# Rescheduling in layer 0, at the end of both routing stages and at the start of the expert stage: output-weight splits, GLA copies, table and level making, first low halves, PE warm-up count

A Trainium2 kernel in raw Bass, reviewed for correctness before it was run.

## The reference

~~~python
import jax, jax.numpy as jnp
from jax import lax
import numpy as np
D_MODEL = 1024
BATCH = 1
SEQ = 1024
DEPTH = 2
ML_HEADS = 4
ML_DK = 64
ML_DV = 128
ML_CHUNK = 64
CONV_K = 4
GLA_HEADS = 4
GLA_DK = 64
GLA_DV = 128
GLA_CHUNK = 64
GLA_LOWRANK = 16
GLA_TAU = 16.0
ML_QK_W = ML_HEADS * ML_DK
ML_V_W = ML_HEADS * ML_DV
GLA_QK_W = GLA_HEADS * GLA_DK
GLA_V_W = GLA_HEADS * GLA_DV
AB_SPLITS = (2 * ML_QK_W, ML_V_W, ML_V_W, ML_HEADS, ML_HEADS, GLA_QK_W, GLA_QK_W, GLA_V_W, GLA_V_W, GLA_LOWRANK)
AB_IN = sum(AB_SPLITS)
AB_OUT = ML_V_W + GLA_V_W
SWA_Q_HEADS = 16
SWA_KV_HEADS = 2
SWA_HEAD_DIM = 64
SWA_GROUP = SWA_Q_HEADS // SWA_KV_HEADS
WINDOW = 128
ROT_DIM = SWA_HEAD_DIM // 4
ROPE_THETA = 500000.0
QKV_W = (SWA_Q_HEADS + 2 * SWA_KV_HEADS) * SWA_HEAD_DIM
N_GROUPS = 4
EXPERTS_PER_GROUP = 8
N_EXPERTS = N_GROUPS * EXPERTS_PER_GROUP
TOP_K = 2
D_FF_EXPERT = 512
MOE_BLOCK = 128
EPS = 1e-6
kernel_name = "hybrid_mlstm_gla_swa_hmoe"
F32 = jnp.float32
def rmsnorm(x, g):
    x32 = x.astype(F32)
    y = x32 * lax.rsqrt(jnp.mean(x32 * x32, axis=-1, keepdims=True) + EPS)
    return (y * g.astype(F32)).astype(x.dtype)
def causal_depthwise_conv(x, w, b):
    y = lax.conv_general_dilated(x, w[:, None, :], window_strides=(1,), padding=[(CONV_K - 1, 0)],
                                 dimension_numbers=('NWC', 'WIO', 'NWC'), feature_group_count=x.shape[-1])
    return y + b
def to_chunks(t, size):
    b, s, h, d = t.shape
    return t.reshape(b, s // size, size, h, d).transpose(0, 3, 1, 2, 4)
def from_chunks(t):
    b, h, nc, l, d = t.shape
    return t.transpose(0, 2, 3, 1, 4).reshape(b, nc * l, h, d)
def mlstm_chunkwise(q, k, v, i_pre, f_pre):
    L = ML_CHUNK
    q = to_chunks(q.astype(F32), L)
    k = to_chunks(k.astype(F32), L) * (ML_DK ** -0.5)
    v = to_chunks(v.astype(F32), L)
    ig = to_chunks(i_pre.astype(F32)[..., None], L)[..., 0]
    logf = jax.nn.log_sigmoid(to_chunks(f_pre.astype(F32)[..., None], L)[..., 0])
    bcum = jnp.cumsum(logf, axis=-1)
    g = bcum[..., -1]
    a = g[..., None] - bcum + ig
    a_max = jnp.max(a, axis=-1)
    wa = jnp.exp(a - a_max[..., None])
    c_chunk = jnp.einsum('bhcs,bhcsk,bhcsv->bhckv', wa, k, v)
    n_chunk = jnp.einsum('bhcs,bhcsk->bhck', wa, k)
    def step(carry, xs):
        c_st, n_st, m_st = carry
        cc, nc, am, gc = xs
        m_new = jnp.maximum(gc + m_st, am)
        s_old = jnp.exp(gc + m_st - m_new)
        s_in = jnp.exp(am - m_new)
        c_new = s_old[..., None, None] * c_st + s_in[..., None, None] * cc
        n_new = s_old[..., None] * n_st + s_in[..., None] * nc
        return (c_new, n_new, m_new), (c_st, n_st, m_st)
    bsz, nh, _, _, dk = k.shape
    dv = v.shape[-1]
    init = (jnp.zeros((bsz, nh, dk, dv), F32), jnp.zeros((bsz, nh, dk), F32), jnp.full((bsz, nh), -jnp.inf, F32))
    mv = lambda t: jnp.moveaxis(t, 2, 0)
    _, (c_prev, n_prev, m_prev) = lax.scan(step, init, (mv(c_chunk), mv(n_chunk), mv(a_max), mv(g)))
    c_prev = jnp.moveaxis(c_prev, 0, 2)
    n_prev = jnp.moveaxis(n_prev, 0, 2)
    m_prev = jnp.moveaxis(m_prev, 0, 2)
    causal = jnp.tril(jnp.ones((L, L), dtype=bool))
    d_log = jnp.where(causal, bcum[..., :, None] - bcum[..., None, :] + ig[..., None, :], -jnp.inf)
    inter_log = bcum + m_prev[..., None]
    m_t = jnp.maximum(inter_log, jnp.max(d_log, axis=-1))
    s_inter = jnp.exp(inter_log - m_t)
    qk = jnp.einsum('bhctk,bhcsk->bhcts', q, k) * jnp.exp(d_log - m_t[..., None])
    num = s_inter[..., None] * jnp.einsum('bhctk,bhckv->bhctv', q, c_prev) + jnp.einsum('bhcts,bhcsv->bhctv', qk, v)
    den = s_inter * jnp.einsum('bhctk,bhck->bhct', q, n_prev) + jnp.sum(qk, axis=-1)
    h = num / jnp.maximum(jnp.abs(den), jnp.exp(-m_t))[..., None]
    return from_chunks(h)
def gla_chunkwise(q, k, v, log_alpha):
    L = GLA_CHUNK
    q = to_chunks(q.astype(F32), L)
    k = to_chunks(k.astype(F32), L) * (GLA_DK ** -0.5)
    v = to_chunks(v.astype(F32), L)
    bcum = jnp.cumsum(to_chunks(log_alpha.astype(F32), L), axis=3)
    g = bcum[..., -1, :]
    q_dec = q * jnp.exp(bcum)
    k_inv = k * jnp.exp(-bcum)
    k_end = k * jnp.exp(g[..., None, :] - bcum)
    s_chunk = jnp.einsum('bhcsk,bhcsv->bhckv', k_end, v)
    def step(s, xs):
        sc, gc = xs
        return jnp.exp(gc)[..., None] * s + sc, s
    bsz, nh, _, _, dk = k.shape
    dv = v.shape[-1]
    mv = lambda t: jnp.moveaxis(t, 2, 0)
    _, s_prev = lax.scan(step, jnp.zeros((bsz, nh, dk, dv), F32), (mv(s_chunk), mv(g)))
    s_prev = jnp.moveaxis(s_prev, 0, 2)
    causal = jnp.tril(jnp.ones((L, L), dtype=bool))
    att = jnp.where(causal, jnp.einsum('bhctk,bhcsk->bhcts', q_dec, k_inv), 0.0)
    o = jnp.einsum('bhctk,bhckv->bhctv', q_dec, s_prev) + jnp.einsum('bhcts,bhcsv->bhctv', att, v)
    return from_chunks(o)
def mlstm_gla_mixer(u, w_in, conv_w, conv_b, ig_b, fg_b, ml_norm, lr_up, gate_b, gla_norm, w_out):
    bsz, s, _ = u.shape
    idx = np.cumsum(AB_SPLITS)[:-1].tolist()
    (ml_qk, ml_v, ml_o, ml_i, ml_f, gq, gk, gv, gg, glr) = jnp.split(u @ w_in, idx, axis=-1)
    ml_qk = jax.nn.silu(causal_depthwise_conv(ml_qk, conv_w, conv_b))
    ml_q, ml_k = jnp.split(ml_qk, 2, axis=-1)
    ml_h = mlstm_chunkwise(ml_q.reshape(bsz, s, ML_HEADS, ML_DK), ml_k.reshape(bsz, s, ML_HEADS, ML_DK),
                           ml_v.reshape(bsz, s, ML_HEADS, ML_DV), ml_i + ig_b, ml_f + fg_b)
    mu = jnp.mean(ml_h, axis=-1, keepdims=True)
    ml_h = (ml_h - mu) * lax.rsqrt(jnp.mean(jnp.square(ml_h - mu), axis=-1, keepdims=True) + EPS)
    ml_out = ml_h.reshape(bsz, s, ML_V_W) * ml_norm.astype(F32) * jax.nn.sigmoid(ml_o.astype(F32))
    log_alpha = jax.nn.log_sigmoid((glr @ lr_up + gate_b).astype(F32)) / GLA_TAU
    gla_h = gla_chunkwise(gq.reshape(bsz, s, GLA_HEADS, GLA_DK), gk.reshape(bsz, s, GLA_HEADS, GLA_DK),
                          gv.reshape(bsz, s, GLA_HEADS, GLA_DV), log_alpha.reshape(bsz, s, GLA_HEADS, GLA_DK))
    gla_h = gla_h * lax.rsqrt(jnp.mean(gla_h * gla_h, axis=-1, keepdims=True) + EPS)
    gla_out = gla_h.reshape(bsz, s, GLA_V_W) * gla_norm.astype(F32) * jax.nn.silu(gg.astype(F32))
    y = jnp.concatenate([ml_out, gla_out], axis=-1).astype(u.dtype)
    return y @ w_out
def partial_rotary(t, cos, sin):
    half = ROT_DIM // 2
    t1 = t[..., :half].astype(F32)
    t2 = t[..., half:ROT_DIM].astype(F32)
    rot = jnp.concatenate([t1 * cos - t2 * sin, t2 * cos + t1 * sin], axis=-1).astype(t.dtype)
    return jnp.concatenate([rot, t[..., ROT_DIM:]], axis=-1)
def swa_sink_attention(u, positions, w_qkv, b_qkv, sinks, w_o, b_o):
    bsz, s, _ = u.shape
    q, k, v = jnp.split(u @ w_qkv + b_qkv, [SWA_Q_HEADS * SWA_HEAD_DIM, (SWA_Q_HEADS + SWA_KV_HEADS) * SWA_HEAD_DIM], axis=-1)
    q = q.reshape(bsz, s, SWA_Q_HEADS, SWA_HEAD_DIM)
    k = k.reshape(bsz, s, SWA_KV_HEADS, SWA_HEAD_DIM)
    v = v.reshape(bsz, s, SWA_KV_HEADS, SWA_HEAD_DIM)
    inv_freq = ROPE_THETA ** (-jnp.arange(0, ROT_DIM, 2, dtype=F32) / ROT_DIM)
    ang = positions.astype(F32)[..., None] * inv_freq
    cos, sin = jnp.cos(ang)[:, :, None, :], jnp.sin(ang)[:, :, None, :]
    q = partial_rotary(q, cos, sin)
    k = partial_rotary(k, cos, sin)
    nb = s // WINDOW
    qb = q.reshape(bsz, nb, WINDOW, SWA_KV_HEADS, SWA_GROUP, SWA_HEAD_DIM)
    kb = k.reshape(bsz, nb, WINDOW, SWA_KV_HEADS, SWA_HEAD_DIM)
    vb = v.reshape(bsz, nb, WINDOW, SWA_KV_HEADS, SWA_HEAD_DIM)
    prev = lambda t: jnp.concatenate([jnp.zeros_like(t[:, :1]), t[:, :-1]], axis=1)
    kk = jnp.concatenate([prev(kb), kb], axis=2)
    vv = jnp.concatenate([prev(vb), vb], axis=2)
    scores = jnp.einsum('bnqhgd,bnkhd->bnhgqk', qb, kk, preferred_element_type=F32) * (SWA_HEAD_DIM ** -0.5)
    qi = jnp.arange(WINDOW)[:, None] + WINDOW
    kj = jnp.arange(2 * WINDOW)[None, :]
    rel = qi - kj
    valid = ((rel >= 0) & (rel < WINDOW))[None] & ((jnp.arange(nb)[:, None, None] > 0) | (kj[None] >= WINDOW))
    scores = jnp.where(valid[None, :, None, None], scores, -jnp.inf)
    sink = sinks.astype(F32).reshape(SWA_KV_HEADS, SWA_GROUP)[None, None, :, :, None]
    m = jnp.maximum(jnp.max(scores, axis=-1), sink)
    p = jnp.exp(scores - m[..., None])
    denom = jnp.sum(p, axis=-1) + jnp.exp(sink - m)
    o = jnp.einsum('bnhgqk,bnkhd->bnhgqd', p, vv.astype(F32)) / denom[..., None]
    o = o.transpose(0, 1, 4, 2, 3, 5).reshape(bsz, s, SWA_Q_HEADS * SWA_HEAD_DIM).astype(u.dtype)
    return o @ w_o + b_o
def hierarchical_moe(u, wg, bg, we, be, w_gate, w_up, w_down):
    bsz, s, d = u.shape
    t = bsz * s
    xt = u.reshape(t, d)
    g_probs = jax.nn.softmax((xt @ wg).astype(F32) + bg.astype(F32), axis=-1)
    g_p, g_idx = lax.top_k(g_probs, 1)
    e_logits = ((xt @ we).astype(F32) + be.astype(F32)).reshape(t, N_GROUPS, EXPERTS_PER_GROUP)
    e_in_group = jnp.take_along_axis(e_logits, g_idx[:, :, None], axis=1)[:, 0]
    top_l, top_i = lax.top_k(e_in_group, TOP_K)
    gates = g_p * jax.nn.softmax(top_l, axis=-1)
    expert_ids = g_idx * EXPERTS_PER_GROUP + top_i
    n_assign = t * TOP_K
    n_blocks = (n_assign + MOE_BLOCK - 1) // MOE_BLOCK + N_EXPERTS
    n_pad = n_blocks * MOE_BLOCK
    flat_e = expert_ids.reshape(-1)
    flat_tok = jnp.repeat(jnp.arange(t, dtype=jnp.int32), TOP_K)
    flat_w = gates.reshape(-1)
    order = jnp.argsort(flat_e)
    e_sorted = flat_e[order]
    counts = jnp.bincount(flat_e, length=N_EXPERTS)
    padded = (counts + MOE_BLOCK - 1) // MOE_BLOCK * MOE_BLOCK
    pad_end = jnp.cumsum(padded)
    pad_start = pad_end - padded
    start = jnp.cumsum(counts) - counts
    dest = pad_start[e_sorted] + jnp.arange(n_assign, dtype=jnp.int32) - start[e_sorted]
    tok_buf = jnp.zeros((n_pad,), jnp.int32).at[dest].set(flat_tok[order])
    w_buf = jnp.zeros((n_pad,), F32).at[dest].set(flat_w[order])
    block_expert = jnp.minimum(jnp.searchsorted(pad_end, jnp.arange(n_blocks, dtype=jnp.int32) * MOE_BLOCK, side='right'), N_EXPERTS - 1)
    x_buf = xt[tok_buf].reshape(n_blocks, MOE_BLOCK, d)
    def expert_block(args):
        xb, e = args
        return (jax.nn.silu(xb @ w_gate[e]) * (xb @ w_up[e])) @ w_down[e]
    y_buf = lax.map(expert_block, (x_buf, block_expert)).reshape(n_pad, d)
    out = jnp.zeros((t, d), F32).at[tok_buf].add(y_buf.astype(F32) * w_buf[:, None])
    return out.astype(u.dtype).reshape(bsz, s, d)
def setup_inputs(seed: int = 0) -> dict:
    key = jax.random.key(seed)
    ks = jax.random.split(key, 32)
    n_even = (DEPTH + 1) // 2
    n_odd = DEPTH // 2
    nrm = lambda k, shape, scale: jax.random.normal(k, shape, F32) * scale
    gain = lambda k, shape: 1.0 + 0.02 * jax.random.normal(k, shape, F32)
    offset = jax.random.randint(ks[1], (BATCH, 1), 0, 4096, dtype=jnp.int32)
    positions = offset + jnp.arange(SEQ, dtype=jnp.int32)[None, :]
    fgate_b = jnp.linspace(3.0, 6.0, ML_HEADS, dtype=F32)[None, :] + 0.1 * jax.random.normal(ks[9], (n_even, ML_HEADS), F32)
    return {
        "x": nrm(ks[0], (BATCH, SEQ, D_MODEL), 1.0),
        "positions": positions,
        "mix_norm": gain(ks[2], (DEPTH, D_MODEL)),
        "ffn_norm": gain(ks[3], (DEPTH, D_MODEL)),
        "final_norm": gain(ks[4], (D_MODEL,)),
        "ab_w_in": nrm(ks[5], (n_even, D_MODEL, AB_IN), D_MODEL ** -0.5),
        "ab_conv_w": nrm(ks[6], (n_even, CONV_K, 2 * ML_QK_W), CONV_K ** -0.5),
        "ab_conv_b": nrm(ks[7], (n_even, 2 * ML_QK_W), 0.02),
        "ml_igate_b": nrm(ks[8], (n_even, ML_HEADS), 0.1),
        "ml_fgate_b": fgate_b,
        "ml_head_norm": gain(ks[10], (n_even, ML_V_W)),
        "gla_w_lr_up": nrm(ks[11], (n_even, GLA_LOWRANK, GLA_QK_W), GLA_LOWRANK ** -0.5),
        "gla_gate_b": nrm(ks[12], (n_even, GLA_QK_W), 0.1),
        "gla_head_norm": gain(ks[13], (n_even, GLA_V_W)),
        "ab_w_out": nrm(ks[14], (n_even, AB_OUT, D_MODEL), AB_OUT ** -0.5),
        "swa_w_qkv": nrm(ks[15], (n_odd, D_MODEL, QKV_W), D_MODEL ** -0.5),
        "swa_b_qkv": nrm(ks[16], (n_odd, QKV_W), 0.02),
        "swa_sinks": nrm(ks[17], (n_odd, SWA_Q_HEADS), 0.5),
        "swa_w_o": nrm(ks[18], (n_odd, SWA_Q_HEADS * SWA_HEAD_DIM, D_MODEL), (SWA_Q_HEADS * SWA_HEAD_DIM) ** -0.5),
        "swa_b_o": nrm(ks[19], (n_odd, D_MODEL), 0.02),
        "router_group_w": nrm(ks[20], (DEPTH, D_MODEL, N_GROUPS), D_MODEL ** -0.5),
        "router_group_b": nrm(ks[21], (DEPTH, N_GROUPS), 0.01),
        "router_expert_w": nrm(ks[22], (DEPTH, D_MODEL, N_EXPERTS), D_MODEL ** -0.5),
        "router_expert_b": nrm(ks[23], (DEPTH, N_EXPERTS), 0.01),
        "expert_w_gate": nrm(ks[24], (DEPTH, N_EXPERTS, D_MODEL, D_FF_EXPERT), D_MODEL ** -0.5),
        "expert_w_up": nrm(ks[25], (DEPTH, N_EXPERTS, D_MODEL, D_FF_EXPERT), D_MODEL ** -0.5),
        "expert_w_down": nrm(ks[26], (DEPTH, N_EXPERTS, D_FF_EXPERT, D_MODEL), D_FF_EXPERT ** -0.5),
    }
def reference(x, positions, mix_norm, ffn_norm, final_norm, ab_w_in, ab_conv_w, ab_conv_b, ml_igate_b, ml_fgate_b,
              ml_head_norm, gla_w_lr_up, gla_gate_b, gla_head_norm, ab_w_out, swa_w_qkv, swa_b_qkv, swa_sinks,
              swa_w_o, swa_b_o, router_group_w, router_group_b, router_expert_w, router_expert_b,
              expert_w_gate, expert_w_up, expert_w_down):
    h = x
    for layer in range(DEPTH):
        j = layer // 2
        u = rmsnorm(h, mix_norm[layer])
        if layer % 2 == 0:
            mix = mlstm_gla_mixer(u, ab_w_in[j], ab_conv_w[j], ab_conv_b[j], ml_igate_b[j], ml_fgate_b[j],
                                  ml_head_norm[j], gla_w_lr_up[j], gla_gate_b[j], gla_head_norm[j], ab_w_out[j])
        else:
            mix = swa_sink_attention(u, positions, swa_w_qkv[j], swa_b_qkv[j], swa_sinks[j], swa_w_o[j], swa_b_o[j])
        h = h + mix.astype(h.dtype)
        u = rmsnorm(h, ffn_norm[layer])
        h = h + hierarchical_moe(u, router_group_w[layer], router_group_b[layer], router_expert_w[layer],
                                 router_expert_b[layer], expert_w_gate[layer], expert_w_up[layer],
                                 expert_w_down[layer]).astype(h.dtype)
    return rmsnorm(h, final_norm)
_drawn_inputs = setup_inputs
def setup_inputs(seed=0):
    import zlib
    import numpy as np
    out = dict(_drawn_inputs(seed))
    spreads = {}
    factors = {'final_norm': 8.272, 'ml_igate_b': 64.0, 'swa_sinks': 8.0, 'router_group_b': 17.244}
    for name, (base, spread) in spreads.items():
        noise = np.random.default_rng([zlib.crc32(name.encode()), seed]).standard_normal(out[name].shape)
        drawn = base * np.exp(spread * noise) if base else spread * noise
        out[name] = __import__('jax').numpy.asarray(drawn.astype(out[name].dtype))
    for name, factor in factors.items():
        out[name] = (out[name] * factor).astype(out[name].dtype)
    return out
~~~

## The kernel before

This version passed the check below.

Parts that the change does not touch are left out, as marked.

~~~python
from contextlib import ExitStack
import concourse.bass as bass
from concourse import mybir
F32 = mybir.dt.float32
F32R = mybir.dt.float32r
I32 = mybir.dt.int32
U32 = mybir.dt.uint32
ALU = mybir.AluOpType
ACT = mybir.ActivationFunctionType
AX = mybir.AxisListType
ds = bass.ds
P = 128
BANK = 512
EPS = 1e-6
NEG = -1e30
ML_HEADS, GLA_HEADS, DK, DV = 4, 4, 64, 128
CONV_K = 4
LOWRANK = 16
GLA_CHUNK = 64
GLA_TAU = 16.0
Q_HEADS, KV_HEADS, HEAD_DIM, WINDOW = 16, 2, 64, 128
ROT = HEAD_DIM // 4
ROPE_THETA = 500000.0
N_GROUPS, PER_GROUP, TOP_K = 4, 8, 2
N_EXPERTS = N_GROUPS * PER_GROUP
# ... lines 26 to 30 left out
class Memory:
# ... lines 32 to 41 left out
    def sb(self, name, shape, dtype=F32):
        return self.ctx.enter_context(self.nc.sbuf_tensor(f"{self.prefix}_{name}", shape, dtype))
    def ps(self, name, shape, dtype=F32):
        return self.ctx.enter_context(self.nc.psum_tensor(f"{self.prefix}_{name}", shape, dtype))
    def sem(self, name):
        self.sems.append(self.nc.alloc_semaphore(f"{self.prefix}_{name}"))
# ... lines 48 to 52 left out
LR_LOW, IF_HIGH, IF_LOW = 32, 64, 96
LEVELS = 1024 // P
TABLE = LEVELS * N_EXPERTS
UNUSED = 2048
GROUP_COLS, ROUTED = 8, 8 + N_EXPERTS
# ... lines 58 to 122 left out
def take_entries(v, R, t, entered):
    if t == 0:
        return v.tensor_scalar(R.made, entered, float(UNUSED), None, ALU.add)
    return v.tensor_tensor(R.rows_y[:] if t + 1 == LEVELS else R.made, R.made, entered, ALU.add)
def take_levels(v, dve, c, R, counted):
    v.tensor_reduce(R.most, counted, AX.X, ALU.max)
    dve.drain()
    v.tensor_scalar(R.full, c["limits"][:, 1:], R.most, None, ALU.is_lt)
# ... lines 131 to 156 left out
def experts(nc, keeper, c, A, layer, R, logits, weight, u_rows, y_rows, raw, raw_ready, over, after, ahead):
    E, UNITS, RAW, SPLIT = N_EXPERTS, 12, len(raw), 4
# ... lines 159 to 162 left out
    with ExitStack() as ctx:
# ... lines 164 to 223 left out
        def gpsimd(pool):
# ... lines 225 to 244 left out
            for e in range(E - 1):
# ... lines 246 to 251 left out
                if e >= 1:
                    finish(e - 1)
            if not weighted:
                after.until_first_tile(pool)
                scatter(E - 1)
        def tensor(pe):
# ... lines 258 to 271 left out
                        cols = slice(n * BANK, (n + 1) * BANK)
                        for t, (x, w) in enumerate(((hi, w_hi), (hi, w_lo), (lo, w_hi))):
                            last = nc.tensor.matmul(out, x[:, k0 + k], w[:, k, cols], start=(first and k == 0 and t == 0),
                                                    stop=(last_unit and k == K - 1 and t == 2))
                last.then_inc(unit_done, 1)
            def gate_up(e, unit):
                pair, u = unit
                pe.wait_ge(x_cols_s, e + 1)
                pe.wait_ge(hid_ready, e + 1)
                for m, out in enumerate((gate_out, up_out)):
                    for half in range(2):
                        multiply((pair, u + 2 * m + half), (x_hi, x_lo), 4 * half, 4, [out[:]], half == 0, half == 1)
            def down_of(e, unit):
                pair, u = unit
                pe.wait_ge(hid_cols_s, e + 1)
                pe.wait_ge(y_copied, e + 1)
                for half in range(2):
                    multiply((pair, u + half), (hid_hi, hid_lo), 2 * half, 2, [y_out[:, 0:BANK], y_out[:, BANK:]], half == 0, half == 1)
            def turn_hid(e):
                pe.wait_ge(hid_ready, e + 2)
                for k in range(4):
                    last = nc.tensor.transpose(hid_turned[:, k], hid[:, k * P:(k + 1) * P], c["ident"][:])
                last.then_inc(hid_turned_s, 1)
            x_diag = [last_parts[:, half * BANK:(half + 1) * BANK] for half in range(2)]
            def spread_weights():
                pe.wait_ge(diag_made, 1)
                for half in range(2):
                    last = nc.tensor.matmul(y_out[:, half * BANK:(half + 1) * BANK], c["ones"][:],
                                            x_diag[half], start=True, stop=True)
                last.then_inc(spread, 1)
            over.tensor(pe)
            for k in range(24):
                nc.tensor.transpose(x_turned[:, k % 4], c["ident"][:], c["ident"][:])
            pe.wait_ge(gathered[0], 16)
            for half in range(2):
                for k in range(4 * half, 4 * half + 4):
                    last = nc.tensor.transpose(x_turned[:, k], x_rows[0][:, k * P:(k + 1) * P], c["ident"][:])
                last.then_inc((first_turned, x_turned_s)[half], 1)
            pe.wait_ge(hid_ready, 1)
            for m, out in enumerate((gate_out, up_out)):
                for half in range(2):
                    if m == 0:
                        pe.wait_ge((first_lo, x_cols_s)[half], 1)
                    elif half == 1:
                        turn_x(1, 1, 0)
                    multiply((-1, 8 + 2 * m + half), (x_hi, x_lo), 4 * half, 4, [out[:]], half == 0, half == 1)
            turn_hid(0)
            if weighted:
                spread_weights()
            with pe.Fori(0, last_pair) as pair:
                for q in range(2):
                    e = 2 * pair + 1 + q
                    gate_up(e, (pair, 6 * q))
                    turn_x(e + 1, q, pair + 1)
                    down_of(e - 1, (pair, 6 * q + 4))
                    turn_hid(e)
            gate_up(E - 1, (last_pair, 0))
            down_of(E - 2, (last_pair, 4))
            turn_hid(E - 1)
            for k in range(14):
                nc.tensor.transpose(x_turned[:, k % 4], c["ident"][:], c["ident"][:])
            down_of(E - 1, (last_pair, 6))
        def scalar(act):
# ... lines 335 to 389 left out
            for cols in row_halves:
                nc.scalar.activation(last_hi[:, cols], y_out[:, cols], ACT.Copy, scale=w_slot[:] if weighted else 1.0).then_inc(last_hi_made, 1)
            if not weighted:
                act.wait_ge(last_made, 2)
                copy_y(E - 1, 1, (last_pair, 7))
        def vector(dve):
            for s in range(SPLIT):
                dve.sem_inc(lo_ready[s], 1)
            dve.sem_inc(hid_ready, 1)
            def make_lo(unit):
                dve.wait_ge(hi_ready, number(unit) + 1)
                hi, lo = split[split_slot(unit)]
                nc.vector.tensor_tensor(lo[:], raw[raw_slot(unit)][:], hi[:].bitcast(F32), ALU.subtract).then_inc(lo_ready[split_slot(unit)], 1)
            def x_low(e):
                dve.wait_ge(x_hi_s, e + 1)
                nc.vector.tensor_tensor(x_lo[:], x_turned[:], x_hi[:].bitcast(F32), ALU.subtract).then_inc(x_cols_s, 1)
            def silu_times_up(e, up_unit):
                dve.wait_ge(unit_done, done_count(up_unit))
                dve.wait_ge(silu_done, e + 1)
                dve.wait_ge(hid_turned_s, e + 1)
                nc.vector.tensor_tensor(hid[:], silu[:], up_out[:], ALU.mult).then_inc(hid_ready, 1)
            def hid_low(e):
                dve.wait_ge(hid_hi_s, e + 1)
                nc.vector.tensor_tensor(hid_lo[:], hid_turned[:], hid_hi[:].bitcast(F32), ALU.subtract).then_inc(hid_cols_s, 1)
            v = nc.vector
            over.vector(dve)
            v.tensor_reduce(g_top[:], logits[:, :, 0:4], AX.X, ALU.max)
            v.tensor_tensor(top[:, 1], R.top[:, :, 1], R.top[:, :, 0], ALU.subtract)
            dve.drain()
            v.tensor_tensor(g_shift[:], logits[:, :, 0:4], bc(g_top[:], 2, 4), ALU.subtract).then_inc(shifted, 1)
            make_lo((-1, 8))
            make_lo((-1, 9))
            for half, (made, done) in enumerate(((first_hi, first_lo), (x_hi_s, x_cols_s))):
                part = slice(4 * half, 4 * half + 4)
                dve.wait_ge(made, 1)
                v.tensor_tensor(x_lo[:, part], x_turned[:, part], x_hi[:, part].bitcast(F32), ALU.subtract).then_inc(done, 1)
            v.memset(y[1][:], 0.0).then_inc(zeroed, 1)
            make_lo((-1, 10))
            make_lo((-1, 11))
            dve.wait_ge(powered, 1)
            v.tensor_reduce(g_sum[:], g_shift[:], AX.X, ALU.add)
            v.tensor_scalar(top[:, 0], top[:, 1], 1.0, None, ALU.add)
            dve.drain()
            v.tensor_tensor(top[:, 0], top[:, 0], g_sum[:], ALU.mult)
            dve.drain()
            v.reciprocal(weight[:, 0], top[:, 0])
            v.tensor_copy(token[:], rows_u[:, E - 1:E])
            dve.drain()
            v.tensor_tensor(weight[:, 1], weight[:, 0], top[:, 1], ALU.mult)
            v.tensor_scalar(tokens[:], c["limits"][:, 0:8], -1.0, token[:], ALU.mult, ALU.add)
            dve.drain()
            v.tensor_tensor(late[:], weight[:], R.late[:], ALU.mult)
            dve.drain()
            v.tensor_tensor(w_last[:], late[:, 0], late[:, 1], ALU.add)
            if weighted:
                dve.drain()
                v.tensor_tensor(last_parts[:].rearrange("p (t n) -> p t n", t=8), bc(c["ident"][:], 1, 8), bc(w_last[:], 2, P), ALU.mult)\
                    .then_inc(diag_made, 1)
            make_lo((-1, 12))
            silu_times_up(0, (-1, 11))
            x_low(1)
            make_lo((-1, 13))
            hid_low(0)
            make_lo((-1, 14))
            if not weighted:
                dve.sem_inc(y_copied, 1)
            make_lo((0, 3))
            for t in range(tiles):
                v.tensor_scalar(hot[:, t], c["iota"][:], tokens[:, t:t + 1], None, ALU.is_equal)
# ... lines 459 to 464 left out
            with dve.Fori(0, last_pair) as pair:
                for q in range(2):
                    e, u = 2 * pair + 1 + q, 6 * q
                    for ahead in range(4, 7):
                        make_lo((pair, u + ahead))
                    silu_times_up(e, (pair, u + 3))
                    x_low(e + 1)
                    make_lo((pair, u + 7))
                    make_lo((pair, u + 8))
                    hid_low(e)
                    make_lo((pair, u + 9))
            for u in range(4, 7):
                make_lo((last_pair, u))
            silu_times_up(E - 1, (last_pair, 3))
            make_lo((last_pair, 7))
            hid_low(E - 1)
            after.vector_early(dve)
# ... lines 482 to 506 left out
    X = Stage()
# ... lines 508 to 511 left out
def experts_over(nc, keeper, c, A, layer, R, u_rows, y_rows):
# ... lines 513 to 515 left out
    E = N_EXPERTS
    with ExitStack() as ctx:
# ... lines 518 to 529 left out
        def each_block(engine, body, first=None, last=None):
            count = engine.value_load(R.levels[0:1, 0:1], min_val=0, max_val=LEVELS - 1)
            with engine.If(count > 0):
                if first is not None:
                    first()
                with engine.Fori(0, LEVELS - 1) as level:
                    with engine.If(count > level):
                        with engine.Fori(0, E) as e:
                            body(level * E + e, e)
                if last is not None:
                    last()
                engine.wait_ge(s["ended"], 1)
# ... lines 542 to 610 left out
    X = Stage()
    X.sync, X.gpsimd, X.tensor, X.scalar, X.vector = sync, gpsimd, tensor, scalar, vector
    return X
def load_first_units(sp, A, layer, raw, raw_ready, slots=range(6)):
    for m, (name, e) in enumerate((("expert_w_gate", 0), ("expert_w_up", 0), ("expert_w_gate", 1))):
        src = A[name][layer, e].rearrange("(p a k) n -> a p k n", p=P, a=2)
        for half in range(2):
            s = 2 * m + half
            if s not in slots:
                continue
            sp.dma_start(raw[s][:].rearrange("p (k n) -> p k n", k=4), src[half]).then_inc(raw_ready[s], 16)
# ... lines 622 to 714 left out
def layer0(nc, c, A, h, row_loads, const_loads, logits, router, gate_rows, u_rows, R, raw_ring, ring_ready, ahead):
    T, SLOTS, RAW, UNITS = 8, 3, 3, 9
    with ExitStack() as ctx:
# ... lines 718 to 776 left out
        EVEN, ODD, C_, AB = (bank(n) for n in (4, 5, 6, 7))
# ... lines 778 to 780 left out
        P_, Q_ = bank(2), bank(3)
# ... lines 782 to 784 left out
        logits_at = lambda u: (Q_ if u < T - 2 else P_)[:, 0:ROUTED]
        counted = bank(1)[:, 0:N_EXPERTS]
        MIXED = T - 2
        out_bank = lambda u, half: Q_ if u < MIXED else (C_, AB)[half]
# ... lines 789 to 793 left out
        names = ("rows_ready", "consts_ready", "filled", "by_channel_turned", "by_channel_made", "small_ready", "small_split", "rooted", "rows_made", "turned_u",
# ... lines 795 to 801 left out
                 "o_turned", "o_hi_made", "o_lo_made", "o_made", "h_made", "h_rooted", "r_rows_made", "r_turned", "r_cols_made", "r_done",
                 "router_scaled", "last_scaled", "last_gained", "last_rows_scaled", "logits_made", "chosen", "ranked", "marked", "entered", "counted", "tables_made")
        s = {n: mem.sem(n) for n in names}
        x_ready, raw_ready, w_ready, gates_ready, x_back, stored, gates_kept = ([mem.sem(f"{n}{j}") for j in range(k)] for n, k in (
# ... lines 806 to 811 left out
        GATES, VALUES, N, GROUPS = 16, 32, 48, 24
# ... lines 813 to 816 left out
        with nc.Block(no_gpsimd_drain=True) as block:
# ... lines 818 to 945 left out
            def _(pe):
# ... lines 947 to 1073 left out
                def states(t):
                    U = U_of(t)
# ... lines 1076 to 1200 left out
                def count():
                    mm(counted, c["ones_exact"][:], R.both[:, (T - 1) % 4], start=True, stop=False)
                    mm(counted, c["ones_exact"][:], R.before[:, (T - 1) % 4], start=False, stop=True).then_inc(s["counted"], 1)
                def between(t, part):
                    u = t - 2
# ... lines 1206 to 1338 left out
            def _(act):
# ... lines 1340 to 1461 left out
                def copy_prob(t):
# ... lines 1463 to 1465 left out
                    a.activation(prob_t[:], C_, ACT.Copy).then_inc(s["prob_copied"], 1)
                def w_high(k):
                    act.wait_ge(w_ready[k], 16)
                    a.activation(w_hi[:, k], w_raw[:, k], ACT.Copy, scale=c["y_gain"][:, k:k + 1]).then_inc(s["w_hi_made"], 1)
# ... lines 1470 to 1495 left out
                            if mixer == 0:
                                last = a.activation(x, x, ACT.Identity, scale=factor, bias=shift[:, t, head:head + 1])
                            else:
                                last = a.activation(x, x, ACT.Copy, scale=factor)
                    last.then_inc(s["rows_scaled"], 1)
                def out_high(u, half):
                    act.wait_ge(s["o_turned"], 2 * u + half + 1)
                    if half == (u >= MIXED) and u >= 1:
                        act.wait_ge(s["o_made"], 2 * u)
                    a.activation(o_hi[:, 4 * half:4 * half + 4], chunks(out_bank(u, half)), ACT.Copy).then_inc(s["o_hi_made"], 1)
                def h_root(u):
                    act.wait_ge(s["h_made"], 2 * u + 2)
                    a.activation(slots[:, u % SLOTS], h[:, u], ACT.Square, accum_out=c["sums"][:, u:u + 1])
                    act.drain()
                    a.activation(root[:, u:u + 1], c["sums"][:, u:u + 1], ACT.Sqrt, bias=c["eps"][:], scale=1.0 / 1024).then_inc(s["h_rooted"], 1)
                def router_cols(u, half):
                    act.wait_ge(s["r_turned"], 2 * u + half + 1)
                    if half == 0 and u >= 1:
                        act.wait_ge(s["r_done"], u)
                    a.activation(r_cols[:, 4 * half:4 * half + 4], chunks(row_bank(u, half)), ACT.Copy).then_inc(s["r_cols_made"], 1)
                def scale_last_rows():
                    rows_b = chunks(slots[:, T % SLOTS])[:, :, 0:64]
                    act.wait_ge(s["last_gained"], 1)
                    act.wait_ge(s["last_scaled"], 1)
                    a.activation(rows_b, rows_b, ACT.Copy, scale=scale[:, T - 1:T]).then_inc(s["last_rows_scaled"], 1)
                copy_k_end(0)
                for t in range(T):
                    u, w = t - 2, t - 3
                    copy_prob(t)
                    if u >= 0:
                        out_high(u, 0)
                        out_high(u, 1)
                    if w >= 0:
                        h_root(w)
                        router_cols(w, 1)
                    if t < 2:
                        w_high(2 * t)
                        w_high(2 * t + 1)
                    if t == 2:
                        w_high(6)
                        w_high(7)
                    scale_ml(t)
                    if t == 1:
                        copy_gla(t)
                    if t >= 1:
                        scale_outputs(t - 1)
                    if t != 1:
                        copy_gla(t)
                    if t + 1 < T:
                        copy_k_end(t + 1)
                    squares(t)
                    if t == 1:
                        w_high(4)
                        w_high(5)
                    if u >= 0:
                        router_cols(u, 0)
                out_high(T - 2, 0)
                out_high(T - 2, 1)
                scale_outputs(T - 1)
                h_root(T - 3)
                router_cols(T - 3, 1)
                router_cols(T - 2, 0)
                out_high(T - 1, 0)
                out_high(T - 1, 1)
                h_root(T - 2)
                router_cols(T - 2, 1)
                router_cols(T - 1, 0)
                h_root(T - 1)
                router_cols(T - 1, 1)
                scale_last_rows()
                act.wait_ge(s["o_made"], 2 * T)
                for u in range(2):
                    act.wait_ge(ring_ready[u], 16)
                    a.activation(ahead.w_hi[u][:], raw_ring[u][:], ACT.Copy).then_inc(ahead.hi_ready, 1)
            @block.vector
            def _(dve):
                v = nc.vector
                flat = lambda x: x[:].rearrange("p t h -> p (t h)")
                def rows_of(t):
                    dve.wait_ge(s["rooted"], t + 1)
                    v.reciprocal(scale[:, t:t + 1], root[:, t:t + 1])
                    dve.drain()
                    if t >= 2:
                        dve.wait_ge(s["turned_u"], t - 1)
                    v.tensor_scalar(rows[t % 2], h[:, t], scale[:, t:t + 1], None, ALU.mult).then_inc(s["rows_made"], 1)
# ... lines 1581 to 1795 left out
                def factors(t):
# ... lines 1797 to 1799 left out
                    v.tensor_tensor(shift[:, t], shift[:, t], rstd[:, t, 0:4], ALU.mult).then_inc(s["rstd_made"], 1)
                def w_low(k):
                    dve.wait_ge(s["w_hi_made"], k + 1)
                    v.scalar_tensor_tensor(w_lo[:, k], w_raw[:, k], c["y_gain"][:, k:k + 1], w_hi[:, k].bitcast(F32), ALU.mult, ALU.subtract).then_inc(s["w_lo_made"], 1)
# ... lines 1804 to 1837 left out
                def take_logits(u, t_ranked, t_entered, summed=None):
# ... lines 1839 to 1842 left out
                        dve.wait_ge(s["entered"], t_entered + 1)
                    last = v.scalar_tensor_tensor(logits[:, u], logits_at(u), scale[:, u:u + 1], c["router_b"][:, 0], ALU.mult, ALU.add)
                    if t_ranked >= 0:
                        last = take_ranks(v, R, t_ranked, ranks_at(t_ranked))
                    if t_entered >= 0:
                        last = take_entries(v, R, t_entered, entered_at(t_entered))
                    last.then_inc(s["logits_made"], 1)
                    dve.drain()
                    choose_first(v, dve, c, R, logits, u)
                    if summed is not None:
                        residual(summed, 0)
                    choose_last(v, dve, c, R, u).then_inc(s["chosen"], 1)
                def mark(t):
                    mark_places(v, dve, c, R, t, s["marked"])
                def entries_of(t):
                    dve.wait_ge(s["entered"], t + 1)
                    take_entries(v, R, t, entered_at(t))
                def ranks_of(t):
                    dve.wait_ge(s["ranked"], t + 1)
                    take_ranks(v, R, t, ranks_at(t))
                    dve.drain()
                weighted_keys(0)
                probabilities(0)
                mask_att(0)
                for t in range(T):
                    u, w = t - 2, t - 3
                    if t < 3:
                        take(42 + 2 * t)
                        take(43 + 2 * t)
                    if t == 2:
                        gate_rows_of(0)
                        w_low(4)
                        w_low(5)
                    if w >= 0:
                        residual(w, 1)
                    if u >= 0:
                        out_low(u, 0)
                    gla_states(t)
                    if u >= 0:
                        out_low(u, 1)
                    if t >= 1:
                        factors(t - 1)
                    if t < 2:
                        w_low(2 * t)
                        w_low(2 * t + 1)
                    if t == 2:
                        w_low(6)
                        w_low(7)
                    combine_ml(t)
                    if w >= 0:
                        scale_of(w)
                        normed_rows(w)
                        take_logits(w, w - 1, w - 2, u)
                    elif u >= 0:
                        residual(u, 0)
                    if t >= 2:
                        gate_rows_of(t - 1)
                    shifts(t)
                    if t + 1 < T:
                        weighted_keys(t + 1)
                    if t + 1 < T:
                        probabilities(t + 1)
                        mask_att(t + 1)
                    if w >= 1:
                        mark(w - 1)
                a, b = T - 2, T - 1
                factors(b)
                out_low(a, 0)
                residual(a - 1, 1)
                out_low(a, 1)
                scale_of(a - 1)
                normed_rows(a - 1)
                residual(a, 0)
                gate_rows_of(b)
                take_logits(a - 1, a - 2, a - 3)
                out_low(b, 0)
                mark(a - 2)
                residual(a, 1)
                out_low(b, 1)
                scale_of(a)
                normed_rows(a)
                dve.wait_ge(s["ranked"], a)
                entries_of(a - 2)
                ranks_of(a - 1)
                mark(a - 1)
                residual(b, 0)
                take_logits(a, -1, -1)
                gain_last_rows()
                residual(b, 1)
                dve.wait_ge(s["ranked"], a + 1)
                entries_of(a - 1)
                ranks_of(a)
                mark(a)
                scale_of(b)
                take_logits(b, -1, -1)
                norm_last_rows()
                ranks_of(b)
                mark(b)
                entries_of(a)
                dve.wait_ge(s["counted"], 1)
                take_levels(v, dve, c, R, counted)
                entries_of(b)
                dve.drain()
                make_tables(v, R).then_inc(s["tables_made"], 1)
def layer1(nc, keeper, before, c, A, h, weight, y_rows, logits, router, u_rows, R, raw_ring, ring_ready, S, ahead):
    n_q, n_kv, half = Q_HEADS * HEAD_DIM, KV_HEADS * HEAD_DIM, ROT // 2
    n_qk, n_heads = n_q + n_kv, Q_HEADS + KV_HEADS
    GROUPS, PER, T = 4, 4, 8
    LAST = GROUPS * T
    OUT = PER * HEAD_DIM
    W_O_HIGH_AT = {1: (0, 1), 2: (2, 3), 3: (4, 5), 4: (6, 7)}
    W_O_LOW_AT = {1: (0,), 2: (2,), 3: (4,), 4: (6,)}
    with ExitStack() as ctx:
        ahead.place(nc, 1, keeper)
        with ExitStack() as under:
            first = Memory(nc, under, "l1o", keeper)
            first.sb("before", [P, 5 * 2048])
            o_hi, o_lo = split_tensor(first, "o", [P, 8, P])
        with ExitStack() as under:
            first = Memory(nc, under, "l1v", keeper)
            first.sb("before", [P, 4 * 2048])
            kv_first = first.sb("kv_first", [P, 1024], F32R)
            first.sb("bias", [P, 1024])
            kv_low = first.sb("kv_low", [P, 8, 256], F32R)
        mem = Memory(nc, ctx, "l1", keeper)
        with ExitStack() as under:
            odd_o = split_tensor(Memory(nc, under, "l1p", keeper), "o", [P, 8, P])
        o_halves = [(o_hi, o_lo), odd_o]
        q = mem.sb("q", [P, T, n_qk])
        mem.sb("ring_rest", [P, 6 * 2048 - T * n_qk])
        w_in_raw = [raw_ring[u][:].rearrange("p (k n) -> p k n", k=2) for u in range(4)]
        bias_o = raw_ring[4][:, 1024:2048]
        w_kv = raw_ring[5][:].rearrange("p (k n) -> p k n", k=8)
        w_hi = mem.sb("w_hi", [P, 8, 1024], F32R)
        with ExitStack() as under:
            w_raw = Memory(nc, under, "l1r", keeper).sb("w_raw", [P, 8, 1024])
# ... lines 1979 to 2019 left out
        entered_at = lambda t: (out if t in (T - 3, T - 1) else Q_)[:, 128:128 + TABLE]
        counted = product[:, 0:N_EXPERTS]
        names = ("pos_ready", "bias_ready", "bias_o_ready", "kv_ready", "router_ready", "gain_ready", "reduced", "sines", "tables",
                 "rows_in", "last_in", "half_in", "half_turned", "half_hi", "half_lo", "combined", "rooted", "u_turned", "hi_made", "lo_made", "kv_hi_made", "kv_lo_made", "w_hi_made", "w_split", "odd_split",
                 "qkv_made", "kv_last_made", "w_used", "taken", "rotated", "h_biased", "k_turned", "keys_made", "q_turned", "q_copied",
                 "queries_turned", "scored", "own_copied", "masked_made", "tops_made", "prob_made", "inv_made", "normed", "prob_turned", "prev_made", "own_made", "out_ready", "q_next",
                 "o_hi_made", "o_lo_made", "o_made", "h_made", "h_squared", "h_rooted", "h_scaled", "r_rows_made", "r_turned", "r_cols_made",
                 "r_made", "router_scaled", "last_gained", "last_rows_scaled", "logits_made", "chosen", "ranked", "marked", "entered", "counted", "tables_made")
        s = {n: mem.sem(n) for n in names}
        w_ready, y_ready, stored = ([mem.sem(f"{n}{j}") for j in range(k)] for n, k in (("w_ready", 4), ("y_ready", 4), ("stored", 3)))
# ... lines 2030 to 2039 left out
        squares = lambda t: bias_o if t == 0 else y[y_slot(t)][0] if t < 4 else work[0][:]
        def w_high(act, u):
            act.wait_ge(w_ready[u], 16)
            before.until_last_unit(act, 4 + u // 2)
            for k in (2 * u, 2 * u + 1):
                last = nc.scalar.activation(w_hi[:, k], w_in_raw[u][:, k % 2], ACT.Copy, scale=c["mix_gain1"][:, k:k + 1])
            last.then_inc(s["w_hi_made"], 1)
        def w_low(dve, u):
            dve.wait_ge(s["w_hi_made"], u + 1)
            before.until_last_unit(dve, 6 + u // 2)
# ... lines 2050 to 2056 left out
        def scalar_early(act):
            a = nc.scalar
            w_high(act, 0)
            w_high(act, 1)
            act.wait_ge(s["reduced"], 1)
            a.activation(sin[:], ang[:], ACT.Sin)
# ... lines 2063 to 2065 left out
        def vector_early(dve):
# ... lines 2067 to 2084 left out
            dve.sem_inc(s["reduced"], 1)
            w_low(dve, 0)
        def sync(sp):
            def load_y(t):
# ... lines 2089 to 2217 left out
        def tensor(pe):
# ... lines 2219 to 2230 left out
            def split_product(out_cols, hi, lo, w_done, part=range(8)):
                for k in part:
                    if w_done is not None:
                        pe.wait_ge(s["w_split"], w_done + k // 2)
                    for b in range(2):
# ... lines 2236 to 2395 left out
            def count():
                nc.tensor.matmul(counted, c["ones_exact"][:], R.both[:, (T - 1) % 4], start=True, stop=False)
                nc.tensor.matmul(counted, c["ones_exact"][:], R.before[:, (T - 1) % 4], start=False, stop=True).then_inc(s["counted"], 1)
            def idle_turns(n):
                for k in range(n):
# ... lines 2401 to 2462 left out
            for n in range(T):
                for g in range(GROUPS):
                    G = GROUPS * n + g
# ... lines 2466 to 2478 left out
        def scalar(act):
# ... lines 2480 to 2535 left out
            def scale_last_rows():
# ... lines 2537 to 2539 left out
                a.activation(rows_b, rows_b, ACT.Copy, scale=scale[:, T - 1:T]).then_inc(s["last_rows_scaled"], 1)
            w_high(act, 2)
            for half, done, signal in ((0, "half_turned", "half_hi"), (1, "u_turned", "hi_made")):
                part = slice(4 * half, 4 * half + 4)
                act.wait_ge(s[done], 1)
                a.activation(u_hi[0][:, part], turned[:, part], ACT.Copy).then_inc(s[signal], 1)
            w_high(act, 3)
            act.wait_ge(s["kv_ready"], 16)
            for k in range(8):
# ... lines 2549 to 2589 left out
        def vector(dve):
# ... lines 2591 to 2731 left out
            first_low()
            w_low(dve, 1)
            w_low(dve, 2)
            rows_in(1)
            w_low(dve, 3)
            cosines()
            dve.wait_ge(s["kv_hi_made"], 1)
# ... lines 2739 to 2789 left out
                for k in W_O_LOW_AT.get(G, ()):
                    w_o_low(k)
            a, b = T - 2, T - 1
            choose_two(a - 1)
            residual(a, 1)
            out_low(LAST - 1)
            mark(a - 2)
            late_scale(a)
            normed_rows(a)
            dve.wait_ge(s["entered"], a - 1)
            ranks_of(a - 1)
            entries_of(a - 2)
            mark(a - 1)
            residual(b, 0)
            take_logits(a, -1, -1)
            choose_one(a)
            choose_two(a)
            gain_last_rows()
            residual(b, 1)
            dve.wait_ge(s["ranked"], a + 1)
            entries_of(a - 1)
            ranks_of(a)
            mark(a)
            late_scale(b)
            take_logits(b, -1, -1)
            choose_one(b)
            choose_two(b)
            norm_last_rows()
            ranks_of(b)
            mark(b)
            entries_of(a)
            dve.wait_ge(s["counted"], 1)
            take_levels(v, dve, c, R, counted)
            entries_of(b)
            dve.drain()
            make_tables(v, R).then_inc(s["tables_made"], 1)
    S.sync, S.gpsimd, S.tensor, S.scalar, S.vector, S.sync_early, S.scalar_early, S.vector_early = sync, gpsimd, tensor, scalar, vector, sync_early, scalar_early, vector_early
    S.until_first_tile = until_first_tile
def finish(nc, keeper, before, c, A, h, weight, y_rows, out, S):
    T, ACC, both = 8, 4, (2, 4, 6)
    with ExitStack() as ctx:
        mem = Memory(nc, ctx, "finish", keeper)
        y = [mem.sb(f"y{j}", [P, 2, 1024]) for j in range(6)]
        diag, gain, junk = mem.sb("diag", [P, T, 2, P]), mem.sb("gain", [P, 1024]), mem.sb("junk", [P, 1024])
        scale, root = mem.sb("scale", [P, T]), mem.sb("root", [P, T])
        mem.sb("pad", [P, 3 * 4096 - 2 * T])
        y += [mem.sb(f"y{j}", [P, 2, 1024]) for j in range(6, T)]
        acc = [mem.ps(f"acc{j}", [P, 1024]) for j in range(ACC)]
        y_ready = [mem.sem(f"y_ready{j}") for j in range(T)]
        diag_made, summed, combined, rooted, gain_ready, made, stored = (
            mem.sem(x) for x in ("diag_made", "summed", "combined", "rooted", "gain_ready", "made", "stored"))
        def sync_early(sp):
            pass
        def sync(sp):
            before.until_last_unit(sp, 4)
            sp.dma_start(gain[:], broadcast_row(A["final_norm"], P)).then_inc(gain_ready, 16)
            before.until_rows_stored(sp)
            for t in range(T):
                if t < 6:
                    before.until_slot_read(sp, t)
                sp.dma_start(y[t][:], y_rows[256 * t:256 * t + 256, :].rearrange("(p k) d -> p k d", k=2)).then_inc(y_ready[t], 16)
            for t in range(T):
                sp.wait_ge(made, t + 1)
                sp.dma_start(out[0, t * P:(t + 1) * P, :], h[:, t]).then_inc(stored, 16)
            sp.wait_ge(stored, 16 * T)
        def gpsimd(pool):
            before.until_last_rows(pool)
        def tensor(pe):
            mm = nc.tensor.matmul
            def rows(t):
# ... lines 2860 to 2867 left out
                for k in (0, 1) if t in both else (1,):
                    for b in range(2):
                        cols = slice(b * BANK, (b + 1) * BANK)
                        mm(acc[t % ACC][:, cols], diag[:, t, k], y[t][:, k, cols], start=(k == 0 or t not in both), stop=False)
            def last_rows(t):
                if t == 0:
# ... lines 2874 to 2894 left out
        def vector(dve):
            def rows(t):
                if t not in both:
                    dve.wait_ge(y_ready[t], 16)
                    nc.vector.scalar_tensor_tensor(h[:, t], y[t][:, 0], weight[:, 0, t:t + 1], h[:, t], ALU.mult, ALU.add)
# ... lines 2900 to 2920 left out
def program(nc, A, out):
    u_rows = nc.dram_tensor("u_rows", (1024, 1024), F32, kind="Internal").ap()
    gate_rows = nc.dram_tensor("gate_rows", (1024, 1024), F32, kind="Internal").ap()
    y_rows = nc.dram_tensor("y_rows", (2048, 1024), F32, kind="Internal").ap()
    with ExitStack() as ctx:
# ... lines 2926 to 2928 left out
        R = Routing(mem)
# ... lines 2930 to 2946 left out
_INS = ["x", "positions", "mix_norm", "ffn_norm", "final_norm", "ab_w_in", "ab_conv_w", "ab_conv_b", "ml_igate_b", "ml_fgate_b",
# ... lines 2948 to 2950 left out
def kernel(**inputs):
# ... lines 2952 to 2956 left out
    for name in _INS:
        a = np.ascontiguousarray(inputs[name])
        arrays[f"in_{name}_dram"] = a
        args[name] = nc.dram_tensor(f"in_{name}_dram", a.shape, mybir.dt.from_np(a.dtype), kind="ExternalInput").ap()
    out = nc.dram_tensor("out_dram", arrays["in_x_dram"].shape, F32, kind="ExternalOutput").ap()
# ... lines 2962 to 2965 left out
~~~

## The change

The edit shortens waits at the seams between stages without changing any arithmetic. In layer 0 the split of output-weight chunks 4 and 5 moves from the end of tile 1 into tile 2, and tile 2's GLA copy goes ahead of the previous tile's output scaling. At the end of both routers the row tables are made and signalled before the overflow level count is computed, so whatever waits for the tables can start sooner. In the expert stage the low half of the first token tile is made before the low half of weight unit 9, and the PE warm-up run is cut from 24 to 10 transposes.

~~~diff
--- before.py
+++ after.py
@@ -299,9 +299,9 @@
                     last = nc.tensor.matmul(y_out[:, half * BANK:(half + 1) * BANK], c["ones"][:],
                                             x_diag[half], start=True, stop=True)
                 last.then_inc(spread, 1)
             over.tensor(pe)
-            for k in range(24):
+            for k in range(10):
                 nc.tensor.transpose(x_turned[:, k % 4], c["ident"][:], c["ident"][:])
             pe.wait_ge(gathered[0], 16)
             for half in range(2):
                 for k in range(4 * half, 4 * half + 4):
@@ -417,13 +417,13 @@
             v.tensor_tensor(top[:, 1], R.top[:, :, 1], R.top[:, :, 0], ALU.subtract)
             dve.drain()
             v.tensor_tensor(g_shift[:], logits[:, :, 0:4], bc(g_top[:], 2, 4), ALU.subtract).then_inc(shifted, 1)
             make_lo((-1, 8))
-            make_lo((-1, 9))
             for half, (made, done) in enumerate(((first_hi, first_lo), (x_hi_s, x_cols_s))):
                 part = slice(4 * half, 4 * half + 4)
                 dve.wait_ge(made, 1)
                 v.tensor_tensor(x_lo[:, part], x_turned[:, part], x_hi[:, part].bitcast(F32), ALU.subtract).then_inc(done, 1)
+            make_lo((-1, 9))
             v.memset(y[1][:], 0.0).then_inc(zeroed, 1)
             make_lo((-1, 10))
             make_lo((-1, 11))
             dve.wait_ge(powered, 1)
@@ -1523,8 +1523,11 @@
                     u, w = t - 2, t - 3
                     copy_prob(t)
                     if u >= 0:
                         out_high(u, 0)
+                        if t == 2:
+                            w_high(4)
+                            w_high(5)
                         out_high(u, 1)
                     if w >= 0:
                         h_root(w)
                         router_cols(w, 1)
@@ -1534,20 +1537,17 @@
                     if t == 2:
                         w_high(6)
                         w_high(7)
                     scale_ml(t)
-                    if t == 1:
+                    if t in (1, 2):
                         copy_gla(t)
                     if t >= 1:
                         scale_outputs(t - 1)
-                    if t != 1:
+                    if t not in (1, 2):
                         copy_gla(t)
                     if t + 1 < T:
                         copy_k_end(t + 1)
                     squares(t)
-                    if t == 1:
-                        w_high(4)
-                        w_high(5)
                     if u >= 0:
                         router_cols(u, 0)
                 out_high(T - 2, 0)
                 out_high(T - 2, 1)
@@ -1870,15 +1870,16 @@
                         take(42 + 2 * t)
                         take(43 + 2 * t)
                     if t == 2:
                         gate_rows_of(0)
-                        w_low(4)
-                        w_low(5)
                     if w >= 0:
                         residual(w, 1)
                     if u >= 0:
                         out_low(u, 0)
                     gla_states(t)
+                    if t == 2:
+                        w_low(4)
+                        w_low(5)
                     if u >= 0:
                         out_low(u, 1)
                     if t >= 1:
                         factors(t - 1)
@@ -1938,13 +1939,13 @@
                 norm_last_rows()
                 ranks_of(b)
                 mark(b)
                 entries_of(a)
-                dve.wait_ge(s["counted"], 1)
-                take_levels(v, dve, c, R, counted)
                 entries_of(b)
                 dve.drain()
                 make_tables(v, R).then_inc(s["tables_made"], 1)
+                dve.wait_ge(s["counted"], 1)
+                take_levels(v, dve, c, R, counted)
 def layer1(nc, keeper, before, c, A, h, weight, y_rows, logits, router, u_rows, R, raw_ring, ring_ready, S, ahead):
     n_q, n_kv, half = Q_HEADS * HEAD_DIM, KV_HEADS * HEAD_DIM, ROT // 2
     n_qk, n_heads = n_q + n_kv, Q_HEADS + KV_HEADS
     GROUPS, PER, T = 4, 4, 8
@@ -2817,13 +2818,13 @@
             norm_last_rows()
             ranks_of(b)
             mark(b)
             entries_of(a)
-            dve.wait_ge(s["counted"], 1)
-            take_levels(v, dve, c, R, counted)
             entries_of(b)
             dve.drain()
             make_tables(v, R).then_inc(s["tables_made"], 1)
+            dve.wait_ge(s["counted"], 1)
+            take_levels(v, dve, c, R, counted)
     S.sync, S.gpsimd, S.tensor, S.scalar, S.vector, S.sync_early, S.scalar_early, S.vector_early = sync, gpsimd, tensor, scalar, vector, sync_early, scalar_early, vector_early
     S.until_first_tile = until_first_tile
 def finish(nc, keeper, before, c, A, h, weight, y_rows, out, S):
     T, ACC, both = 8, 4, (2, 4, 6)
~~~

## The check

The check is the build for the chip, then a run in the instruction-level simulator with its race detector on. The run must end, and the outputs must be finite and agree with the reference within bounds. The ways it can end:

A. it passes
B. a data race: two accesses to the same memory (SBUF, PSUM or DRAM) that nothing orders, a PSUM bank conflict among them
C. a semaphore race: a wait that different increments can meet, or an increment or clear that is not ordered with a wait and can change what the wait sees
D. deadlock or hang: instructions wait on each other for ever, whether the build finds the cycle, the simulator stops, or the run times out
E. NaN or inf turns up in an output or on the way
F. wrong values: finite, but they differ from the reference by more than the check allows
G. a read of memory that was never written or still holds another tile's data, or an access out of bounds
H. the build refuses the kernel: no space, an operand or instruction that the hardware rules do not allow, or a check of the builder such as low-precision accumulation
I. the chip stops the program with an error

## The review, before the run

**Level count after the table signal (least trusted).** `take_levels` reads PSUM `counted` and writes `R.most`, `R.full` and, in its hidden tail, presumably `R.levels`. Every engine that runs `each_block` later executes `engine.value_load(R.levels[0:1, 0:1], ...)`.
- Before the edit, `make_tables(v, R).then_inc(s["tables_made"], 1)` came after a drain that followed `take_levels`, so `tables_made` also covered the levels. Now it does not, and `take_levels` is handed no semaphore.
- What remains is the boundary between stages. Layer 0 runs inside its own `with nc.Block(no_gpsimd_drain=True) as block:`, and the experts are emitted outside it. Neither `experts` nor `experts_over` receives `tables_made` or any other semaphore of layer 0's `s`.
- Yet `experts` touches `logits`, the tables and PSUM from the start, for example the warm-up transposes into `x_turned`. That fits a drain and barrier at the end of the Block, which would also cover the levels.
- For layer 1 the corresponding Block end is in omitted lines. If experts 1 shared a Block with layer 1 and relied on `tables_made`, the level loads would race.

**Does `make_tables` need the levels?** It takes only `v` and `R`. The visible code builds entries through `take_entries` into `R.made` and `R.rows_y` without `R.full`. `entries_of(b)` and the drain still precede it.

**`counted` bank.** PE signals `counted` on the second matmul and DVE waits for 1. The read is now later, so the risk is a PE write to that bank after `entered` or `tables_made`. None is visible, though `idle_turns` in layer 1 is partly hidden.

**Weight chunks 4 and 5.**
- ACT order stays 0,1 / 2,3 / 4,5 / 6,7, and DVE order is the same. `w_low(k)` waits `w_hi_made >= k + 1`: 5 and 6 for the moved pair, reached by the fifth and sixth `w_high`.
- At t=2 ACT runs `out_high(0,0)`, chunks 4 and 5, then `out_high(0,1)`. DVE runs `out_low(0,0)`, `gla_states(2)`, chunks 4 and 5, then `out_low(0,1)`.
- The new dependency is that `gla_states(2)` no longer follows these low halves. PE could already not finish the second half of tile 0's output product before `gla_states(2)`, because `out_low(0,1)` came after it. A cycle would need PE to wait on chunk 4 or 5 earlier than that.
- Chunks 6 and 7 were already made after `out_low(0,1)`, so PE must wait on the weight count and cannot lean on DVE order.

**`copy_gla(2)` before `scale_outputs(1)`.** Tile 1 already used this order.
- With `SLOTS` = 3, tiles 1 and 2 use different slots if the copies follow the `t % SLOTS` pattern.
- Unlike t=1, DVE now reaches `gate_rows_of(1)` in this trip, which may wait for `scale_outputs(1)`. A hang would need PE's GLA output for tile 2 to depend on later DVE work such as `weighted_keys(3)`. The masked scores for tile 2 were made in trip 1, so this looks open-ended in the right direction.
- PE turns tile 0 in trip 2, and its rows were scaled in ACT trip 1.

**Unit 9's low half.** Its high half comes from the `ahead.w_hi[u]` loop with u=1 in layer 0; layer 1's counterpart is hidden. PE uses unit 8 after `first_lo` and unit 9 only after `x_cols_s`. Both token halves depend only on the PE transposes and ACT copies that come earlier. Units 8 to 11 have four distinct split slots, so no slot wait loops back. The increment counts are unchanged.

**Warm-up 24 to 10.** These transposes carry no semaphore, and real transposes overwrite the region after `gathered[0]`. Only PE timing changes.

**Shapes, dtypes, numerics.** No operand, shape or rounding changes. No allocation changes.

Chances: A 66%, B 17%, C 2%, D 7%, E 1%, F 4%, G 2%, H 1%, I 0%.

Forecast: A.

## The result

The version failed with a data race.

~~~text
RaceCondition: Single-core race (core 0)
READ(l0_prep) without proper synchronization with prior op WRITE(l0_prep) which is DVE instruction #590, but this READ is only synchronized with DVE instructions through #588.
Prior Instruction I-5130 : DVE TensorTensor wait:S[l0_entered]>=7 out=[dt.float32@l0_prep_set:[[384, 128], [1, 256]]] in=[dt.float32@l0_prep_set:[[384, 128], [1, 256]], dt.float32@l0_pair1_set+640:[[1024, 128], [1, 256]]] op=AluOpType.add 
Current Instruction I-5132 : DVE TensorTensor wait:S[l0_entered]>=8 out=[dt.int32@base_rows_y_set:[[256, 128], [1, 256]]] in=[dt.float32@l0_prep_set:[[384, 128], [1, 256]], dt.float32@l0_pair3_set+128:[[1024, 128], [1, 256]]] op=AluOpType.add 
~~~

## The repair

A later version passed the same check. Against the failing version:

~~~diff
--- before.py
+++ after.py
@@ -1934,18 +1934,19 @@
                 entries_of(a - 1)
                 ranks_of(a)
                 mark(a)
                 scale_of(b)
                 take_logits(b, -1, -1)
                 norm_last_rows()
                 ranks_of(b)
                 mark(b)
                 entries_of(a)
+                dve.drain()
                 entries_of(b)
                 dve.drain()
                 make_tables(v, R).then_inc(s["tables_made"], 1)
                 dve.wait_ge(s["counted"], 1)
                 take_levels(v, dve, c, R, counted)
 def layer1(nc, keeper, before, c, A, h, weight, y_rows, logits, router, u_rows, R, raw_ring, ring_ready, S, ahead):
     n_q, n_kv, half = Q_HEADS * HEAD_DIM, KV_HEADS * HEAD_DIM, ROT // 2
     n_qk, n_heads = n_q + n_kv, Q_HEADS + KV_HEADS
     GROUPS, PER, T = 4, 4, 8
@@ -2813,18 +2814,19 @@
             mark(a)
             late_scale(b)
             take_logits(b, -1, -1)
             choose_one(b)
             choose_two(b)
             norm_last_rows()
             ranks_of(b)
             mark(b)
             entries_of(a)
+            dve.drain()
             entries_of(b)
             dve.drain()
             make_tables(v, R).then_inc(s["tables_made"], 1)
             dve.wait_ge(s["counted"], 1)
             take_levels(v, dve, c, R, counted)
     S.sync, S.gpsimd, S.tensor, S.scalar, S.vector, S.sync_early, S.scalar_early, S.vector_early = sync, gpsimd, tensor, scalar, vector, sync_early, scalar_early, vector_early
     S.until_first_tile = until_first_tile
 def finish(nc, keeper, before, c, A, h, weight, y_rows, out, S):
     T, ACC, both = 8, 4, (2, 4, 6)
~~~

## Which parts matter

Each of these was run through the same check:

- only the part of the repair at lines 1943 to 1943 (from `entries_of(b)`) of the failing version: failed with a data race ("RaceCondition: Single-core race (core 0) / READ(l1_turning) without proper synchronization with prior op WRITE(l1_turning) which is DVE instruction #1496, but this READ is only synchronized with DVE instructions through #1494. / Prior Instruction I-11187 : DVE TensorTensor wait:S[l1_entered]>=7 out=[dt.float32@l1_turning_set:[[416, 128], [1, 256]]] in=[dt.float32@l1_turning_set:[[416, 128], [1, 256]], dt.float32@l1_wide1_set+1152:[[1536, 128], [1, 256]]] op=AluOpType.add ")
- only the part of the repair at lines 2822 to 2822 (from `entries_of(b)`) of the failing version: failed with a data race, as before

## Why

The race is in the last two steps of a running sum held in `R.made`. `take_entries` reads `R.made`, adds the `entered` block, and writes back to `R.made` for middle tiles. For the last tile it writes `R.rows_y`:

`return v.tensor_tensor(R.rows_y[:] if t + 1 == LEVELS else R.made, R.made, entered, ALU.add)`

`LEVELS` is 1024 // 128 = 8 and `T` is 8, so `a` = 6 and `b` = 7. `entries_of(a)` waits for `entered` to reach 7, then reads and writes `R.made`. `entries_of(b)` waits for 8, reads `R.made`, and writes `R.rows_y`, because 7 + 1 equals `LEVELS`.

The tool message matches. The prior instruction waits for `S[l0_entered]>=7` and has `l0_prep` as both output and input. The current one waits for `>=8`, reads `l0_prep` and writes `base_rows_y`. The width of 256 is `TABLE` = 8 × 32. So `l0_prep` is where layer 0 keeps `R.made`.

In the passing version two lines stood between these steps: `dve.wait_ge(s["counted"], 1)` and `take_levels(v, dve, c, R, counted)`. The second contains `dve.drain()` after its `tensor_reduce`. That drain exists for `R.most`, but it also finished the write of `R.made` before `entries_of(b)` read it.

The edit moved both lines below `make_tables`. The two additions became neighbours with no drain between them. Both run on DVE, but the detector does not take program order alone as ordering: it finds the read covered only through #588, and the write is #590. The wait on `entered` does not help. It gates the input that `entries_of(b)` adds, and `entries_of` shows no increment tied to the write of `R.made`. The `dve.drain()` after `entries_of(b)` comes too late.

The same edit was made at the end of layer 1, with the same fault. There the running sum lies in `l1_turning`.

The repair puts `dve.drain()` between `entries_of(a)` and `entries_of(b)` in both layers. The Trainium skill's "PSUM — Partial Sum Buffer" says a drain waits for the engine to go fully idle. By that account it is a real ordering of the write before the read, and not merely a way to quiet the checker; this was not run on a chip.

The partial runs show that both lines are needed. With only the layer 0 drain, the run gets past `l0_prep` and fails on `l1_turning`. With only the layer 1 drain, it fails as before.

The rest of the edit stays in the repaired version, which passes. That covers the weight chunks, `copy_gla`, unit 9, the warm-up count and the later `take_levels`. Apart from the drain that the move of `take_levels` took out from between the two additions, none of them caused this failure.

The evidence does not settle what #589 is, or what the hidden end of `take_levels` does. In the passing version the old wait on `counted` stood beside the drain. The repair shows that a drain alone between the two additions is enough for this check. Restoring the old order in both layers would also bring the drain back; on top of the other edits that is not run.

## On a chip

It may do harm: the Trainium skill's "VectorE: DVE Perf Modes" reports, for the patterns measured there, stale values on trn2 when one VectorE instruction reads what the one just before it wrote, with no semaphore or other op between. If that happened here, stale partial sums would go into `R.rows_y`. Whether this pair would really read stale data, given its wait on `entered`, is not run on a chip.

## The review in hindsight

The review chose A. The gap opens under `make_tables`, at a sentence that is true as written: "`entries_of(b)` and the drain still precede it." The review checked the edge from `entries_of(b)` to `make_tables` and stopped there. It did not ask whether `entries_of(b)` was still ordered after `entries_of(a)`.

The moved call was studied for what it reads and writes itself, `counted`, `R.most`, `R.full` and the levels, and for who touches those later. The data races it named, the level loads across the stage boundary and a later PE write to the `counted` bank, are different ones that no run reported.

The visible code was enough. `take_entries` shows that both steps read `R.made` and that the first one writes it. `entries_of` is a wait and that call, with no drain. `take_levels` shows `dve.drain()` in its visible lines. Nearby code also marks the convention: `ranks_of` ends in `dve.drain()`, and the opening of the experts' vector program drains between dependent DVE steps. Asking what the moved lines had been separating would have left `entries_of(a)` directly before `entries_of(b)`.

## What to carry to other kernels

When a call is moved out from between two others, list the drains and waits inside it and ask which neighbours they were ordering, not only what the call itself reads and writes. On VectorE, program order does not make a read after a write safe, so the writes before the lost drain need comparing with the accesses after it, starting with the newly adjacent pair. A semaphore wait on another engine's data does not by itself order the waiting engine's own earlier write. When the same move is made in two places, check and repair both: here either drain alone still failed.
